# A change to a kernel

A Trainium2 kernel in Tile. Each change is traced through the code before it is run; then its result is given, and at the end why.

## The inputs

From the reference program:

~~~python
D_MODEL = 1024
BATCH = 1
SEQ = 512
DEPTH = 2
N_A = DEPTH // 2
N_B = DEPTH - N_A
EPS = 1e-6
D_FF = ((8 * D_MODEL + 3 * 256 - 1) // (3 * 256)) * 256
SSM_EXPAND = 2
D_INNER = SSM_EXPAND * D_MODEL
SSM_HEADDIM = 64
SSM_HEADS = D_INNER // SSM_HEADDIM
SSM_STATE = 128
SSM_GROUPS = 4
SSM_HPG = SSM_HEADS // SSM_GROUPS
CONV_W = 4
SSD_CHUNK = 256
D_XBC = D_INNER + 2 * SSM_GROUPS * SSM_STATE
D_SSM_IN = D_INNER + D_XBC + SSM_HEADS
NSA_HEADS = 16
NSA_KV_HEADS = 4
NSA_GROUP = NSA_HEADS // NSA_KV_HEADS
NSA_HEAD_DIM = 64
CMP_BLOCK = 32
CMP_STRIDE = 16
CMP_HIDDEN = 256
SEL_BLOCK = 64
N_SEL = 16
WINDOW = 512
Q_BLOCK = 128
N_BRANCH = 3
D_NSA_Q = NSA_HEADS * NSA_HEAD_DIM + NSA_HEADS * N_BRANCH
D_KV = 6 * NSA_KV_HEADS * NSA_HEAD_DIM
ROPE_THETA = 500000.0
ROT_DIMS = NSA_HEAD_DIM // 4
kernel_name = "yoco_mamba2_nsa_hybrid"
~~~

The reference program's inputs, by name, type and shape:

~~~text
x: float32 [1, 512, 1024]
c: float32 [1, 1024]
mod_w: float32 [2, 1024, 6144]
mod_b: float32 [2, 6144]
norm_pre_mix: float32 [2, 1024]
norm_post_mix: float32 [2, 1024]
norm_pre_ffn: float32 [2, 1024]
norm_post_ffn: float32 [2, 1024]
ffn_w_in: float32 [2, 1024, 5632]
ffn_w_out: float32 [2, 2816, 1024]
ssm_w_in: float32 [1, 1024, 5152]
ssm_conv_w: float32 [1, 4, 3072]
ssm_conv_b: float32 [1, 3072]
ssm_dt_bias: float32 [1, 32]
ssm_a_log: float32 [1, 32]
ssm_d: float32 [1, 32]
ssm_norm: float32 [1, 2048]
ssm_w_out: float32 [1, 2048, 1024]
kv_norm: float32 [1024]
kv_mod_w: float32 [1024, 2048]
kv_mod_b: float32 [2048]
w_kv: float32 [1024, 1536]
cmp_pos_k: float32 [32, 64]
cmp_w1_k: float32 [2048, 256]
cmp_w2_k: float32 [256, 64]
cmp_pos_v: float32 [32, 64]
cmp_w1_v: float32 [2048, 256]
cmp_w2_v: float32 [256, 64]
nsa_w_q: float32 [1, 1024, 1072]
nsa_w_o: float32 [1, 1024, 1024]
~~~

## The kernel

This version passes the check below. Parts that the changes do not touch are left out, as marked.

~~~python
from contextlib import ExitStack
import numpy as np
import concourse.bass as bass
import concourse.tile as tile
from concourse import mybir
from concourse._compat import with_exitstack
F32 = mybir.dt.float32
F32R = mybir.dt.float32r
BF16 = mybir.dt.bfloat16
I32 = mybir.dt.int32
AF = mybir.ActivationFunctionType
OP = mybir.AluOpType
AX = mybir.AxisListType
P = 128
S = 512
D = 1024
DFF = 2816
KD = D // P
KF = DFF // P
DI = 2048
KI = DI // P
EPS = 1e-6
NEG = -1.0e30
N_ACC = 2
MODS_SSM = (0, 0, 0, 4, 8)
MODS_FFN = (3, 4)
MODS_BEHIND = (40, 41, 42)
PLAIN = 5
FULL = [slice(0, S)]
HALVES = [slice(0, S // 2), slice(S // 2, S)]
def run(steps):
    for _ in steps:
        pass
class Weights:
    def __init__(self, kern, dram, start=0):
        self.kern, self.dram = kern, dram
        self.unit, self.skip, self.left = start // 8, start % 8, 0
        self.queue = []
    def prefetch(self):
        self.queue.append(self.kern.split_unit(self.dram[self.unit]))
        self.unit += 1
    def next(self, count=1):
        if self.left == 0:
            if not self.queue:
                self.prefetch()
            self.hi, self.lo = self.queue.pop(0)
            self.left, self.skip = 8 - self.skip, 0
        i = 8 - self.left
        self.left -= count
        assert self.left >= 0
        return (self.hi[:, i * P:(i + count) * P], self.lo[:, i * P:(i + count) * P])
    def held(self):
        assert self.left == 0
        hi, lo = self.kern.split_unit(self.dram[self.unit], held=True)
        self.unit += 1
        return [(hi[:, i * P:(i + 1) * P], lo[:, i * P:(i + 1) * P]) for i in range(8)]
class Late:
    def __init__(self, kern):
        self.kern, self.flat, self.made = kern, [], {}
    def add(self, x):
        self.flat.append(x)
    def __len__(self):
        return len(self.flat)
    def __getitem__(self, k):
        if k not in self.made:
            m = self.kern.big(dt=F32R)
            self.kern.split(m[:, 0], m[:, 1], self.flat[k])
            self.made[k] = (m[:, 0], m[:, 1])
        return self.made[k]
class Kernel:
    def __init__(self, ctx, tc, a):
        self.tc, self.nc, self.a = tc, tc.nc, a
        pool = lambda name, bufs=1, **kw: ctx.enter_context(tc.tile_pool(name=name, bufs=bufs, **kw))
        self.const = pool("const")
        self.rawp = pool("rawp", 4)
        self.wp = pool("wp", 6)
        self.t2 = pool("t2", 8)
        self.b4 = pool("b4", 33)
        self.small = pool("small", 2)
        self.psum = pool("psum", 3, space=bass.MemoryType.PSUM)
        self.dram = pool("dram", 1, space=bass.MemoryType.DRAM)
    def acc(self):
        return self.psum.tile([P, 512], F32, name="acc", bufs=N_ACC)
    def seg(self):
        return self.psum.tile([P, 512], F32, name="seg", bufs=6 - N_ACC)
    def banks(self, n, i=0):
        if n == 2:
            return [self.acc(), self.acc()] if i == 0 else [self.seg(), self.seg()]
        return [self.acc() for _ in range(min(n, N_ACC))] + [self.seg() for _ in range(n - N_ACC)]
    def mi(self):
        return self.psum.tile([P, 512], F32, name="mi", bufs=2)
    def tmp(self, shape=(P, 512), dt=F32):
        return self.t2.tile(list(shape), dt, name="t2")
    def big(self, shape=(P, 2, 512), dt=F32):
        return self.b4.tile(list(shape), dt, name="b4")
    def split(self, hi, lo, src, bias=None):
        nc = self.nc
        if bias is None:
            nc.scalar.activation(hi, src, AF.Copy)
            nc.vector.tensor_tensor(out=lo, in0=src, in1=hi.bitcast(F32), op=OP.subtract)
        else:
            nc.scalar.activation(hi, src, AF.Identity, bias=bias)
            nc.vector.scalar_tensor_tensor(out=lo, in0=src, scalar=bias, in1=hi.bitcast(F32),
                                           op0=OP.add, op1=OP.subtract)
    def split_unit(self, dram, held=False):
        nc = self.nc
        raw = self.rawp.tile([P, 1024], F32, name="raw")
        nc.sync.dma_start(raw, dram)
        if held:
            hi, lo = self.big((P, 1024), F32R), self.big((P, 1024), F32R)
        else:
            hi, lo = (self.wp.tile([P, 1024], F32R, name="w") for _ in range(2))
        self.split(hi, lo, raw)
        return hi, lo
    def mm3(self, ps, wh, wl, xh, xl, start, stop, more=False):
        nc = self.nc
        nc.tensor.matmul(ps, wh, xh, start=start, stop=False, skip_group_check=more)
        nc.tensor.matmul(ps, wh, xl, start=False, stop=False, skip_group_check=more)
        nc.tensor.matmul(ps, wl, xh, start=False, stop=stop, skip_group_check=more)
    def linear(self, weights, x, ps=None):
        ps = self.acc() if ps is None else ps
        for k, (xh, xl) in enumerate(x):
            wh, wl = weights.next()
            self.mm3(ps, wh, wl, xh, xl, k == 0, k == len(x) - 1)
        return ps
    def product(self, ps, x, w, start):
        for k in range(4):
            ks = slice(k * P, (k + 1) * P)
            self.mm3(ps, w[:, 0, ks], w[:, 1, ks], x[k][0], x[k][1], start and k == 0, k == 3, more=True)
    def factors(self, h, x, ks):
        nc = self.nc
# ... lines 132 to 135 left out
        for name, k0, sl in (("11", 0, HALVES[0]), ("21", 0, HALVES[1]), ("22", 4, HALVES[1]), ("12", 4, HALVES[0])):
            u[name] = self.tmp((P, 2, 256))
            for k, (hi, lo) in enumerate(part(k0, sl)):
                nc.vector.tensor_tensor(out=u[name][:, k], in0=hi.bitcast(F32), in1=lo.bitcast(F32), op=OP.add)
        s1, s2, s3 = (self.tmp((P, 2, 256)) for _ in range(3))
# ... lines 141 to 144 left out
        def done(name, s):
            t = self.big((P, 2, 2, 256), F32R)
            self.split(t[:, 0], t[:, 1], s)
            x.setdefault(name, []).extend((t[:, 0, k], t[:, 1, k]) for k in range(2))
# ... lines 149 to 153 left out
    def rights(self, dram, i):
        nc = self.nc
        xr, yr = (self.rawp.tile([P, 1024], F32, name="raw") for _ in range(2))
# ... lines 157 to 159 left out
        t1, t2, t3, t4 = (self.st.tile([P, 512], F32, name="st") for _ in range(4))
# ... lines 161 to 168 left out
    def seven(self, dram, units, x, done, first):
        nc = self.nc
        late = None
        for i in list(units) + [None]:
            if i is not None:
# ... lines 174 to 176 left out
                b1, b2, b3 = one[:, 0:256], two[:, 0:256], two[:, 256:512]
                self.product(b1, x["a11"], w["b11"](), True)
                nc.scalar.activation(pa[:, 0:256], b1, AF.Copy)
                self.product(b3, x["a12"], w["b21"](), True)
                nc.vector.tensor_tensor(out=pa[:, 0:256], in0=pa[:, 0:256], in1=b3, op=OP.add)
            if late is not None:
                j, lw, l1, l2, la, lb = late
                self.product(l1, x["s4"], lw["b22"](), False)
                self.product(l2, x["a22"], lw["t4"](), False)
                nc.vector.tensor_tensor(out=la[:, 256:512], in0=la[:, 256:512], in1=l2, op=OP.add)
                done(j, la, lb, l1)
                late = None
            if i is not None:
                self.product(b1, x["s2"], w["t2"](), False)
                nc.scalar.activation(pa[:, 256:512], b1, AF.Copy)
                self.product(b2, x["s3"], w["t3"](), True)
                self.product(b1, x["s1"], w["t1"](), False)
                nc.scalar.activation(pb, b1, AF.Copy)
                nc.vector.tensor_tensor(out=pb, in0=pb, in1=b2, op=OP.add)
                late = (i, w, b1, b2, pa, pb)
    def split_half(self, src):
        w = self.wp.tile([P, 2, 512], F32R, name="w")
        self.split(w[:, 0], w[:, 1], src)
        return w
    def linear_start(self, weights, x, count, parts):
        pss = self.banks(count)
        ws = [weights.held() for _ in range(count)]
        for sl in parts:
            for ps, w in zip(pss, ws):
                for k, (xh, xl) in enumerate(x):
                    self.mm3(ps[:, sl], w[k][0], w[k][1], xh[:, sl], xl[:, sl], k == 0, k == len(x) - 1)
        return pss
    def mod(self, n, behind=False):
        nc = self.nc
        raw = self.rawp.tile([P, 1024], F32, name="raw")
        nc.sync.dma_start(raw, self.a["mod"][n])
        i = nc.vector.scalar_tensor_tensor(out=raw, in0=raw, scalar=1.0, in1=self.cs, op0=OP.mult, op1=OP.mult,
                                           accum_out=self.modc[:, n:n + 1])
        if behind:
            self.tc.keep_in_program_order(i)
        nc.vector.tensor_tensor(out=self.modc[:, n:n + 1], in0=self.modc[:, n:n + 1],
                                in1=self.col("mod_b", n), op=OP.add)
    def mod_cols(self, first):
        return self.modc[:, first:first + KD]
    def col(self, name, i=0, n=1):
        o = VEC[name][0] + i
        return self.vec[:, o:o + n]
    def scale_cols(self, gain, mod0, plus):
        o = self.const.tile([P, KD], F32, name=f"sc_{gain[0]}_{gain[1]}")
        self.nc.vector.scalar_tensor_tensor(out=o, in0=self.mod_cols(mod0), scalar=float(plus),
                                            in1=self.col(gain[0], gain[1], KD), op0=OP.add, op1=OP.mult)
        return o
    def rsqrt(self, sums, n):
        nc = self.nc
        w = sums.shape[-1]
        v = self.small.tile([P, 4], F32, name="v")[:, 0:w]
        nc.vector.tensor_scalar(v, sums, -0.5 / n, -0.5 * EPS, op0=OP.mult, op1=OP.add)
        y0 = self.small.tile([P, 4], I32, name="y0")[:, 0:w]
        nc.vector.tensor_scalar(y0, v.bitcast(I32), -0.5, 519526879.0, op0=OP.mult, op1=OP.add)
        y = y0.bitcast(F32)
        t = self.small.tile([P, 4], F32, name="t")[:, 0:w]
        for i in range(3):
# ... lines 239 to 244 left out
            y2 = self.small.tile([P, 4], F32, name="y2")[:, 0:w]
# ... lines 246 to 248 left out
    def rstd(self, sums, n):
        nc = self.nc
        ps = self.mi()
        for t in range(4):
            nc.tensor.matmul(ps[:, t:t + 1], sums[:, t * P:(t + 1) * P], self.ones[:, 0:1], start=True, stop=True)
        y = self.rsqrt(ps[:, 0:4], n)
        ps = self.mi()
        for t in range(4):
            nc.tensor.transpose(ps[:, t * P:(t + 1) * P], y[:, t:t + 1].to_broadcast([P, P]), self.ident)
        return ps
    def unit_rows(self, x, out):
        nc = self.nc
        n = len(x)
        s = self.small.tile([P, 4], F32, name="sx", bufs=4)[:, 0:n]
# ... lines 263 to 274 left out
    def turned(self, xn, k, count=1):
        ps = self.mi()
        n = len(xn)
        for j in range(count):
            for t in range(n):
                at = (j * n + t) * P
                self.nc.tensor.transpose(ps[:, at:at + P], xn[t][:, (k + j) * P:(k + j + 1) * P], self.ident)
        return [ps[:, j * n * P:(j + 1) * n * P] for j in range(count)]
    def modulate(self, h, src, scale, shift, k, sl):
        nc = self.nc
        u = self.tmp((P, sl.stop - sl.start))
        if k % 2:
            nc.vector.tensor_scalar(u, src, scale[:, k:k + 1], shift[:, k:k + 1], op0=OP.mult, op1=OP.add)
        else:
            nc.scalar.activation(u, src, AF.Identity, scale=scale[:, k:k + 1], bias=shift[:, k:k + 1])
        self.split(h[k][0][:, sl], h[k][1][:, sl], u)
    def rows(self, cols):
        nc = self.nc
        o = self.big((P, D))
        for i in range(2):
            ps = self.mi()
            for j in range(4):
                nc.tensor.transpose(ps[:, j * P:(j + 1) * P], cols[:, 4 * i + j:4 * i + j + 1].to_broadcast([P, P]),
                                    self.ident)
            nc.scalar.activation(o[:, i * 512:(i + 1) * 512], ps, AF.Copy)
        return o
    def pairs(self, n):
        out = []
        for _ in range(n):
            t = self.big(dt=F32R)
            out.append((t[:, 0], t[:, 1]))
        return out
    def mm3_rows(self, ps, x, t, wh, wl, start, stop):
        nc = self.nc
        ts = slice(t * P, (t + 1) * P)
        nc.tensor.matmul(ps, x[0][:, ts], wh, start=start, stop=False)
        nc.tensor.matmul(ps, x[0][:, ts], wl, start=False, stop=False)
        nc.tensor.matmul(ps, x[1][:, ts], wh, start=False, stop=stop)
    def project_out(self, dram, x, x_src, gain, x_dst, first=None, after=None, mods=(), held=(), nk=None, at=None):
        nc = self.nc
        nk = nk or len(x)
        row = self.rows(gain)
        sq = self.small.tile([P, 2, 4], F32, name="sq")
        yg = [None] * 4
        def evacuate(ps, t, c):
            junk = self.tmp()
            nc.scalar.activation(junk, ps, AF.Square, accum_out=sq[:, c, t:t + 1])
            if yg[t] is None:
                yg[t] = self.big((P, D))
            cs = slice(512 * c, 512 * c + 512)
            nc.vector.tensor_tensor(out=yg[t][:, cs], in0=ps, in1=row[:, cs], op=OP.mult)
        cols = [0, 1]
        if first is not None:
# ... lines 328 to 330 left out
            for k in range(nk):
                wh, wl = weights.next(4)
                if at is not None and k in at:
                    at[k]()
                for t in range(4):
                    self.mm3_rows(pss[t], x[k], t, wh, wl, k == 0, k == nk - 1)
# ... lines 337 to 342 left out
        for i in range(2):
            if first is not None:
                weights = Weights(self, dram, 4 * nk)
            elif i == 0:
                held += [self.split_unit(dram[k], held=True) for k in range(len(held), nk)]
            ts = [2 * i, 2 * i + 1]
            pss = self.banks(2, i) if first is not None else self.banks(4, i)
            apart = nk if held else 6
            kept = []
            for k in range(nk):
                for ci, c in enumerate(cols):
                    if held:
                        wh, wl = (w[:, 512 * c:512 * c + 512] for w in held[k])
                    else:
                        wh, wl = weights.next(4)
                    if k >= nk - apart:
                        kept.append((k, ci, wh, wl))
                        continue
                    for t in ts:
                        self.mm3_rows(pss[2 * ci + t - ts[0]], x[k], t, wh, wl, k == 0, k == nk - 1)
            for t in ts:
                for k, ci, wh, wl in kept:
                    self.mm3_rows(pss[2 * ci + t - ts[0]], x[k], t, wh, wl, k == 0, k == nk - 1)
                for ci, c in enumerate(cols):
                    evacuate(pss[2 * ci + t - ts[0]], t, c)
            for part in ([t] for t in ts) if after is None else [ts]:
                lo, hi = part[0], part[-1] + 1
                s = self.small.tile([P, 2], F32, name="s")[:, 0:hi - lo]
                nc.vector.tensor_tensor(out=s, in0=sq[:, 0, lo:hi], in1=sq[:, 1, lo:hi], op=OP.add)
                rs = self.rsqrt(s, D)
                for t in part:
                    for cs in [slice(0, D)] if after is not None else [slice(0, 512), slice(512, D)]:
                        nc.vector.scalar_tensor_tensor(out=xin[t][:, cs], in0=yg[t][:, cs], scalar=rs[:, t - lo:t - lo + 1],
                                                       in1=xin[t][:, cs], op0=OP.mult, op1=OP.add)
# ... lines 377 to 381 left out
    def constants(self, places, name):
        t = self.big((P, sum(n for _, n in places.values())))
        self.nc.sync.dma_start(t, self.a[name])
        return lambda key: t[:, places[key][0]:places[key][0] + places[key][1]]
    def load_x(self, src):
        out = []
        for t in range(4):
            out.append(self.big((P, D)))
            self.nc.sync.dma_start(out[t], src[t])
        return out
    def x_scratch(self, name):
        return self.dram.tile([4, P, D], F32, name=name)
    def run(self, out):
        nc = self.nc
        a = self.a
        self.vec = self.const.tile([P, NVEC], F32, name="vec")
        self.modc = self.const.tile([P, 112], F32, name="modc")
        self.ident = self.const.tile([P, P], F32, name="ident")
        self.identb = self.const.tile([P, P], BF16, name="identb")
        self.ones = self.const.tile([P, P], F32, name="ones")
        crow = self.rawp.tile([P, D], F32, name="raw")[0:1]
# ... lines 403 to 407 left out
        nc.gpsimd.memset(self.ones, 1.0)
        nc.vector.tensor_copy(out=self.identb, in_=self.ident)
        for i in range(2):
            ps = self.mi()
            nc.tensor.matmul(ps, self.ones[0:1, :], crow[:, i * 512:(i + 1) * 512], start=True, stop=True)
            nc.scalar.activation(self.cs[:, i * 512:(i + 1) * 512], ps, AF.Silu)
        xa, xb, xc = (self.x_scratch(n) for n in ("xa", "xb", "xc"))
# ... lines 415 to 418 left out
    def before(self, gain, mod0, keep=None):
        h, scales = [], []
        def after(xn, sl):
            if not h:
                h.extend(self.pairs(KD))
                scales.append(self.scale_cols(gain, mod0 + 8, 1.0))
            scale = scales[0]
            for k in range(0, KD, 2):
                src = self.turned(xn, k, 2)
                for j in range(2):
                    self.modulate(h, src[j], scale, self.mod_cols(mod0), k + j, sl)
                    if keep is not None:
                        self.nc.scalar.activation(keep[k + j][:, sl], src[j], AF.Copy)
        return h, after
    def ffn(self, i, h, x_src, x_dst):
# ... lines 434 to 441 left out
        for f in range(KF):
# ... lines 443 to 447 left out
            self.split(m[:, 0], m[:, 1], s)
            mid.append((m[:, 0], m[:, 1]))
            if f >= start:
                for j in mods[(f - start) * each:(f - start + 1) * each]:
# ... lines 452 to 456 left out
        h, after = self.before(("kv_norm", 0), 96, keep)
        self.project_out(self.a["ffn_out0"], mid, x_src, gain, x_dst, first, after)
        return h, keep
    def ffn_seven(self, win, h, pss, x_src, x_dst):
# ... lines 461 to 463 left out
        def tile(f):
            if f % 2 == 0:
                flat.append(self.big())
            return flat[f // 2][:, f % 2]
        def start(f, pa, pb):
            s = self.tmp()
            nc.scalar.activation(s, pa, AF.Silu)
            m = tile(f)
            nc.vector.tensor_tensor(out=m, in0=s, in1=pb, op=OP.mult)
            mid.add(m)
        es = ExitStack()
        self.st = es.enter_context(self.tc.tile_pool(name="seven", bufs=5))
# ... lines 476 to 499 left out
        def done(i, a, b, b1):
            nc.scalar.activation(a, a, AF.Silu)
            m = tile(i // 2)
            nc.vector.tensor_tensor(out=m[:, 0:256], in0=a[:, 0:256], in1=b1, op=OP.mult)
            nc.vector.tensor_tensor(out=m[:, 256:512], in0=a[:, 256:512], in1=b, op=OP.mult)
            mid.add(m)
# ... lines 506 to 509 left out
    def conv(self, ps, j):
        nc = self.nc
        t = self.tmp()
        nc.scalar.activation(t, ps, AF.Identity, scale=self.col("conv_w", 3 * 24 + j), bias=self.col("conv_b", j))
        for i in (1, 2, 3):
            nc.vector.scalar_tensor_tensor(out=t[:, i:S], in0=ps[:, 0:S - i], scalar=self.col("conv_w", (3 - i) * 24 + j),
                                           in1=t[:, i:S], op0=OP.mult, op1=OP.add)
        return t
    def steps(self, ps, c):
# ... lines 519 to 539 left out
        dt = self.keep.tile([P, 4, 32], F32, name="dt")
        nc.vector.scalar_tensor_tensor(out=dt.rearrange("p b h -> p (b h)"), in0=p, scalar=2.0, in1=m,
                                       op0=OP.mult, op1=OP.add)
        al = self.keep.tile([P, 32], F32, name="al")
# ... lines 544 to 553 left out
        yield
        self.tc.keep_in_program_order(nc.tensor.matmul(v[:, 0:4:2], tri, da[:, 0:4:2], start=True, stop=True))
        nc.tensor.matmul(v[:, 1:4:2], tri, da[:, 1:4:2], start=True, stop=False)
        nc.tensor.matmul(v[:, 1:4:2], self.ones, da[:, 0:4:2], start=False, stop=True)
        nc.tensor.matmul(last, self.ones, da[:, 0], start=True, stop=False)
        nc.tensor.matmul(last, self.ones, da[:, 1], start=False, stop=True)
        acs = self.tmp((P, 4, 32))
        nc.vector.tensor_copy(out=acs, in_=v)
        self.nacs = self.keep.tile([P, 4, 32], F32, name="nacs")
        nc.vector.tensor_scalar(self.nacs, acs, -1.0, None, op0=OP.mult)
        self.tdt = self.keep.tile([P, 2, 32], F32, name="tdt")
# ... lines 565 to 569 left out
        for b in range(4):
            nc.tensor.transpose(pt[0:32, b * P:(b + 1) * P], acs[:, b], self.ident)
        at = self.tmp((32, 512))
        nc.scalar.activation(at, pt[0:32, :], AF.Copy)
        self.acsd = self.dram.tile([32, S], F32, name="acsd")
        nc.sync.dma_start(self.acsd, at)
        self.dt = dt
    def mamba(self, x, x_src, x_dst):
        nc = self.nc
        with ExitStack() as es:
            self.keep = es.enter_context(self.tc.tile_pool(name="ssm", bufs=1))
# ... lines 581 to 585 left out
            scale = self.const.tile([P, KD], F32, name="sc_first")
            pss = self.banks(6)
            for k in range(KD):
                self.mod(k)
# ... lines 590 to 597 left out
            def split_two(g, i):
                for u in yn[g][2 * i:2 * i + 2]:
                    m = self.big(dt=F32R)
                    self.split(m[:, 0], m[:, 1], u)
                    xo.append((m[:, 0], m[:, 1]))
            mods = range(16, 24)
            for g in range(4):
# ... lines 605 to 608 left out
                if g == 0:
                    with self.tc.manual_schedule(engines={mybir.EngineType.Activation}):
# ... lines 611 to 618 left out
                        w.prefetch()
                        ts.append(self.conv(self.linear(w, h), tiles[5]))
                        for i in range(6):
                            nc.scalar.activation(u[i], ts[i], AF.Silu)
                        z = [self.big(), self.big()]
                        w.prefetch()
                        zs.append(self.gate(w, h, z[0][:, 0]))
                        w.prefetch()
                        run(steps)
                        zs.append(self.gate(w, h, z[0][:, 1], self.seg()))
                        zs.append(self.gate(w, h, z[1][:, 0], self.seg()))
                else:
                    for i in range(6):
# ... lines 632 to 639 left out
                out, end = self.ssd(g, u[0], u[1], u[2:], w, h, c, zs, 2 if g < 3 else 0)
                yn.append(out)
                ends.append(end)
            def last():
                split_two(3, 0)
                split_two(3, 1)
            gain = self.scale_cols(("post_mix", 0), 16, 0.0)
            h, after = self.before(("pre_ffn", 0), 24)
            self.project_out(self.a["ssm_out"], xo, x_src, gain, x_dst, self.banks(4), after, range(24, 40), nk=KI,
                             at={2: ends.pop(), 6: last})
        return h
    def gate(self, w, h, out, ps=None):
        ps = self.linear(w, h, ps)
        self.nc.scalar.activation(out, ps, AF.Silu)
        return out
    def exponents(self, hd, c):
        nc = self.nc
        e = self.big((P, 768))
        nc.sync.dma_start(e[:, 0:512], self.acsd[hd:hd + 1, :].to_broadcast([P, 512]))
        v = e[:, 0:512].rearrange("p (k b l) -> p k b l", k=2, b=2)
        mask = c("mask_t")[:, None, :].to_broadcast([P, 2, P])
        nc.gpsimd.tensor_tensor(out=e[:, 512:768].rearrange("p (k l) -> p k l", k=2), in0=v[:, :, 1], in1=mask,
                                op=OP.add)
        nc.gpsimd.tensor_tensor(out=v[:, :, 0], in0=v[:, :, 0], in1=mask, op=OP.add)
        return e
    def ssd(self, g, bt, ct, xs, w, h, c, zs, ahead):
# ... lines 666 to 674 left out
        for k in range(2):
            nc.tensor.matmul(ps[:, k * 256:(k + 1) * 256], bt[:, k * 256:k * 256 + P], ct[:, k * 256:(k + 1) * 256],
                             start=True, stop=True)
        nc.scalar.activation(cb[:, 0:512], ps, AF.Copy)
        ps = self.mi()
        for k in range(2):
            nc.tensor.matmul(ps[:, k * P:(k + 1) * P], bt[:, k * 256 + P:(k + 1) * 256],
                             ct[:, k * 256 + P:(k + 1) * 256], start=True, stop=True)
        for k in range(2):
            nc.tensor.transpose(ps[:, 256 + k * P:256 + (k + 1) * P], bt[:, k * P:(k + 1) * P], self.ident)
# ... lines 685 to 689 left out
        for b in range(4):
# ... lines 691 to 693 left out
            v = ps.rearrange("p (h d) -> p h d", d=64)
            hs = slice(8 * g, 8 * g + 8)
            nc.vector.tensor_tensor(out=xd[b // 2][:, b % 2].rearrange("p (h d) -> p h d", d=64), in0=v,
                                    in1=self.dt[:, b, hs, None].to_broadcast([P, 8, 64]), op=OP.mult)
# ... lines 698 to 705 left out
        ssq = self.small.tile([P, 512], F32, name="ssq")
        out = []
        for j in range(4):
# ... lines 709 to 711 left out
            if j == 3:
                if not zs[j:]:
                    w.prefetch()
                for _ in range(ahead):
                    w.prefetch()
            for i, m in enumerate(now):
                hd = 8 * g + 2 * j + i
                for at, n, b in ((0, 256, 0), (256, 256, 2), (512, 128, 1), (640, 128, 3)):
                    nc.scalar.activation(m[:, at:at + n], m[:, at:at + n], AF.Exp, bias=self.nacs[:, b, hd:hd + 1])
                nc.vector.tensor_tensor(out=m, in0=m, in1=cb, op=OP.mult)
                mh.append(m)
            py = self.mi()
            with self.tc.manual_schedule(engines={mybir.EngineType.PE}):
                for k in range(2):
                    for i in (1, 0):
                        hc = (2 * j + i) * 64
                        nc.tensor.matmul(py[64 * i:64 * i + 64, k * 256:(k + 1) * 256], xd[k][:, 0, hc:hc + 64],
                                         mh[i][:, k * 256:(k + 1) * 256], start=True, stop=False)
                    for i in (1, 0):
                        hc = (2 * j + i) * 64
                        nc.tensor.matmul(py[64 * i:64 * i + 64, k * 256 + P:(k + 1) * 256], xd[k][:, 1, hc:hc + 64],
                                         mh[i][:, 512 + k * P:512 + (k + 1) * P], start=False, stop=True)
            pi = self.mi()
            nc.tensor.matmul(pi[:, 0:256], st[:, j * P:(j + 1) * P], ct[:, 256:512], start=True, stop=True)
            nc.vector.tensor_tensor(out=ea[:, j], in0=ea[:, j], in1=pi[:, 0:256], op=OP.mult)
            if j % 2 == 0:
# ... lines 738 to 746 left out
            if j:
                nc.vector.tensor_tensor(out=ssq, in0=ssq, in1=sq, op=OP.add)
            out.append(y)
        def end():
            rs = self.rstd(ssq, 512)
            for j in range(4):
                nc.vector.scalar_tensor_tensor(out=out[j], in0=out[j], scalar=self.col("ssm_norm", 4 * g + j), in1=rs,
                                               op0=OP.mult, op1=OP.mult)
# ... lines 755 to 771 left out
    def compress_in(self, ps, t, t2):
        nc = self.nc
        d = self.tmp((P, 2, 256))
        nc.scalar.activation(d, ps.rearrange("p (i two) -> p two i", two=2), AF.Copy)
        for i in range(2):
            for par in range(2):
                nc.sync.dma_start(t2[64 * par:64 * par + 64, 2 * t + i], d[64 * i:64 * i + 64, par])
# ... lines 779 to 792 left out
    def compress(self, blocks, which, c):
        nc = self.nc
        weights = Weights(self, self.a["cmp1_" + which])
        ps = self.mi()
        for r, (hi, lo) in enumerate(blocks):
            wh, wl = weights.next(2)
            self.mm3(ps[:, 0:256], hi, lo, wh, wl, r == 0, r == 15)
# ... lines 800 to 802 left out
        for b in range(2):
            nc.tensor.matmul(ps[:, b * P:(b + 1) * P], hid[:, b * P:(b + 1) * P], c("add_pe"), start=True, stop=True)
        ht = self.tmp((P, 2, P))
        nc.scalar.activation(ht.rearrange("p a b -> p (a b)"), ps[:, 0:256], AF.Silu)
        return ht
    def nsa(self, came, x_src, x_dst):
        nc = self.nc
        hk, xt = came
        with ExitStack() as es:
            keep = self.keep = es.enter_context(self.tc.tile_pool(name="att", bufs=1))
            c = self.constants(CST_A, "cst_a")
            self.mask_q = keep.tile([P, P], BF16, name="mask_q")
            nc.vector.tensor_copy(out=self.mask_q, in_=c("mask_q"))
            rot = self.big()
            self.cos, self.sin = rot[:, 0], rot[:, 1]
            nc.sync.dma_start(self.cos, self.a["cos"])
            nc.sync.dma_start(self.sin, self.a["sin"])
            w2 = keep.tile([P, 2, 192], F32, name="w2")
            nc.sync.dma_start(w2, self.a["cmp2"])
            kc = keep.tile([P, 4, 64], F32, name="kc")
# ... lines 823 to 831 left out
            ks = [[self.big(dt=F32R) for _ in range(2)] for _ in range(4)]
            for br in range(2):
                for t in range(2):
                    def spread(hl, br=br, t=t):
                        for i in range(2):
                            for part in range(2):
                                for half in range(2):
                                    nc.sync.dma_start(ks[2 * t + i][part][64 * half:64 * half + 64, br].bitcast(F32),
                                                      hl[64 * i:64 * i + 64, part].bitcast(F32))
                    run(self.rope(tile(), 1.0, self.tmp(), spread))
            blocks = {which: self.compress_blocks(t2[which], which) for which in "kv"}
            pv = self.banks(4)
            for k in range(KD):
                wh, wl = w.next(4)
                for b in range(4):
                    bs = slice(b * P, (b + 1) * P)
                    self.mm3(pv[b], hk[k][0][:, bs], hk[k][1][:, bs], wh, wl, k == 0, k == KD - 1)
            vt = []
            for b in range(4):
                if b % 2 == 0:
                    v2 = self.big()
                nc.scalar.activation(v2[:, b % 2], pv[b], AF.Copy)
                vt.append(v2[:, b % 2])
            scale = self.scale_cols(("pre_mix", 8), 48 + 8, 1.0)
            h = self.pairs(KD)
            for k in range(KD):
                self.modulate(h, xt[k], scale, self.mod_cols(48), k, FULL[0])
            w = Weights(self, self.a["q"])
            ps = self.linear(w, h)
            gt = self.tmp((64, 512))
            nc.scalar.activation(gt, ps[0:64], AF.Copy)
            ps = self.mi()
            for b in range(4):
                nc.tensor.transpose(ps[:, b * 64:(b + 1) * 64], gt[:, b * P:(b + 1) * P], self.ident[0:64, 0:64])
            gates = keep.tile([P, 4, 64], F32, name="gates")
            nc.vector.tensor_scalar(gates.rearrange("p a b -> p (a b)"), ps[:, 0:256], -80.0, None, op0=OP.max)
            nc.scalar.activation(gates, gates, AF.Exp, scale=-1.0)
            nc.vector.tensor_scalar(gates, gates, 1.0, None, op0=OP.add)
            nc.vector.reciprocal(gates, gates)
            flats = {}
            def queries(t):
                if t % 2 == 0:
                    flats[t // 2] = self.big()
                ps = self.acc()
                for k, (xh, xl) in enumerate(h):
                    wh, wl = w.next()
                    self.mm3(ps, wh, wl, xh, xl, k == 0, k == KD - 1)
                    yield
                yield from self.rope(ps, 0.125, flats[t // 2][:, t % 2], lambda hl: qs.update({t: hl}))
            qs = {}
            run(queries(0))
            ht = {}
            for which in "kv":
                ht[which] = self.compress(blocks[which], which, c)
            w.prefetch()
            ps = self.mi()
            for b in range(2):
                nc.tensor.matmul(ps[:, 0:P], w2[:, b, 0:P], ht["k"][:, b], start=b == 0, stop=b == 1)
            v = ps[:, 0:P].rearrange("p (h c) -> p h c", c=32)
            for i in range(2):
                nc.vector.tensor_copy(out=kc[64 * i:64 * i + 64, :, 32 * i:32 * i + 32], in_=v[64 * i:64 * i + 64])
            vc = self.big((P, 4, 2, P))
            nc.gpsimd.memset(vc, 0.0)
            rep = self.big((P, 2, 4, 4, 32))
            for b in range(2):
                nc.vector.tensor_copy(out=rep[:, b], in_=ht["v"][:, b].rearrange("p (h c) -> p h c", c=32)[:, :, None, :]
                                      .to_broadcast([P, 4, 4, 32]))
            ps = self.mi()
            for kv in range(4):
                for b in range(2):
                    nc.tensor.matmul(ps[:, 64 * kv:64 * kv + 64], rep[:, b, kv].rearrange("p a c -> p (a c)"),
                                     w2[:, b, P:192], start=b == 0, stop=b == 1)
            v = ps[:, 0:256].rearrange("p (h d) -> p h d", d=64)
            for j in range(4):
                nc.vector.tensor_copy(out=vc[32 * j:32 * j + 32, :, j // 2, 64 * (j % 2):64 * (j % 2) + 64],
                                      in_=v[32 * j:32 * j + 32])
            order = (3, 2, 1, 0)
            fills = {3: 1, 2: 1, 1: 2, 0: 5}
            units = [(t, b) for t in range(8) for b in order]
            o, pos, pcs, p, held = [], {}, {}, {}, []
            def av(t, b):
                if b == order[0]:
                    pos[t] = self.acc()
                self.weigh(pos[t], p.pop((t, b)), vt, t, b, b == order[0])
                if b == order[-1]:
                    nc.tensor.matmul(pos[t], vc[:, t // 2, t % 2], pcs[t // 2], start=False, stop=True,
                                     skip_group_check=True)
                    m = self.big(dt=F32R)
                    self.split(m[:, 0], m[:, 1], pos.pop(t))
                    o.append((m[:, 0], m[:, 1]))
            with self.tc.manual_schedule(engines={mybir.EngineType.PE, mybir.EngineType.Activation}):
                w.prefetch()
                p[0, order[0]] = self.scores(qs[0], ks[0], 0, order[0])
                fill, behind, small = queries(1), iter(()), iter(())
                for _ in range(KD + 1):
                    next(fill)
                self.normalise(p[0, order[0]], gates, 0, order[0])
                for n, (t, b) in enumerate(units):
                    if b == order[0]:
                        behind, fill = fill, queries(t + 2) if t + 2 < 8 else iter(())
                        if t % 2 == 0:
                            pcs[t // 2] = self.tmp()
                            small = self.compressed(flats[t // 2], kc[:, t // 2], gates, t // 2, c, pcs[t // 2])
                    nxt = units[n + 1] if n + 1 < len(units) else None
                    if nxt is not None:
                        p[nxt] = self.scores(qs[nxt[0]], ks[nxt[0] // 2], nxt[0], nxt[1])
                    if b == order[0]:
                        next(behind, None)
                    done = self.turn_over(p[t, b], b, 0)
                    if n:
                        av(*units[n - 1])
                    done += self.turn_over(p[t, b], b, 1)
                    p[t, b]["w"] = done
                    for _ in range(fills[b]):
                        next(fill, None)
                    if nxt is not None:
                        self.normalise(p[nxt], gates, *nxt)
                    if t + 3 < 8 and b == order[1]:
                        w.prefetch()
                    if (t, b) in ((6, 2), (7, 3), (7, 1)):
                        held.append(self.split_unit(self.a["o"][len(held)]))
                    next(behind, None)
                    next(small, None)
                    if b == order[0]:
                        next(small, None)
                av(*units[-1])
            gain = self.scale_cols(("post_mix", 8), 48 + 16, 0.0)
            h, after = self.before(("pre_ffn", 8), 48 + 24)
            self.project_out(self.a["o"], o, x_src, gain, x_dst, after=after, held=held)
        return h
    def compressed(self, flat, kc, gates, kv, c, o):
        nc = self.nc
        add = c("cmp_add").rearrange("p (b c) -> p b c", c=32)
        ok = c("cmp_ok").rearrange("p (b c) -> p b c", c=32)
        ps = self.mi()
        for b in range(4):
            for i in range(2):
                nc.tensor.matmul(ps[:, b * P + 64 * i:b * P + 64 * i + 64], flat[:, i, b * P:(b + 1) * P], kc,
                                 start=True, stop=True)
        s = self.tmp((P, 4, 4, 32))
        sv = s.rearrange("p b h c -> p (b h) c")
        pv = ps.rearrange("p (b h c) -> p b h c", b=4, h=4)
        nc.vector.tensor_tensor(out=s, in0=pv, in1=add[:, :, None, :].to_broadcast([P, 4, 4, 32]), op=OP.add)
        yield
        m = self.small.tile([P, 16], F32, name="cm")
        nc.vector.tensor_reduce(m, sv, axis=AX.X, op=OP.max)
        nc.vector.tensor_tensor(out=sv, in0=sv, in1=m[:, :, None].to_broadcast([P, 16, 32]), op=OP.subtract)
        yield
        nc.scalar.activation(s, s, AF.Exp)
        nc.vector.tensor_tensor(out=s, in0=s, in1=ok[:, :, None, :].to_broadcast([P, 4, 4, 32]), op=OP.mult)
        yield
        d = self.small.tile([P, 4, 4], F32, name="cd")
        dv = d.rearrange("p b h -> p (b h)")
        nc.vector.tensor_reduce(dv, sv, axis=AX.X, op=OP.add)
        nc.vector.tensor_scalar(dv, dv, 1.0, None, op0=OP.max)
        nc.vector.reciprocal(dv, dv)
        nc.vector.tensor_tensor(out=d, in0=d, in1=gates[:, :, 12 * kv:12 * kv + 12:3], op=OP.mult)
        nc.vector.tensor_tensor(out=sv, in0=sv, in1=dv[:, :, None].to_broadcast([P, 16, 32]), op=OP.mult)
        yield
        ps = self.mi()
        for b in range(4):
            nc.tensor.transpose(ps[:, b * P:(b + 1) * P], s[:, b].rearrange("p h c -> p (h c)"), self.ident)
        nc.scalar.activation(o, ps, AF.Copy)
    def scores(self, q, ks, t, b):
        nc = self.nc
        n = (b + 1) * P
        bs = slice(b * P, n)
        both = b < 2
        nm = self.small.tile([P, 4], F32, name="nm", bufs=4)
        d = self.small.tile([P, 4], F32, name="d", bufs=4)
        if both:
            pt = self.big((P, 4, n))
            p = [pt[:, i] for i in range(4)]
        else:
            pt = [self.big((P, 2, n)) for _ in range(2)]
            p = [pt[i // 2][:, i % 2] for i in range(4)]
        for br in range(1 if both else 2):
            banks = [self.seg(), self.seg()]
            for n_pass, (x, y) in enumerate(((0, 0), (0, 1), (1, 0))):
                for i in range(2):
                    at = slice(64 * i, 64 * i + 64)
                    if both:
                        v, k = banks[i][:, 0:2 * n].rearrange("p (r k) -> p r k", r=2), ks[y][at, :, 0:n]
                    else:
                        v, k = banks[i][:, 0:n], ks[y][at, br, 0:n]
                    nc.tensor.matmul(v, q[at, x, bs], k, start=n_pass == 0, stop=False, skip_group_check=True)
            for i in range(2):
                for r in range(2 if both else 1):
                    nc.tensor.matmul(banks[i][:, (r + 1) * n - P:(r + 1) * n], self.identb, self.mask_q, start=False,
                                     stop=True, skip_group_check=True)
            for i in range(2):
                per = 2 if both else 1
                o = 2 * i + br
                nc.vector.tensor_reduce(nm[:, o:o + per], banks[i][:, 0:per * n].rearrange("p (r k) -> p r k", k=n),
                                        axis=AX.X, op=OP.max, negate=True)
                for r in range(per):
                    nc.scalar.activation(p[o + r], banks[i][:, r * n:(r + 1) * n], AF.Exp, bias=nm[:, o + r:o + r + 1],
                                         accum_out=d[:, o + r:o + r + 1])
        return {"p": p, "d": d}
    def normalise(self, unit, gates, t, b):
        nc = self.nc
        d = unit["d"]
        nc.vector.reciprocal(d, d)
        g = gates[:, b, 6 * t:6 * t + 6].rearrange("p (i r) -> p i r", r=3)[:, :, 1:3]
        nc.vector.tensor_tensor(out=d.rearrange("p (i r) -> p i r", r=2), in0=d.rearrange("p (i r) -> p i r", r=2),
                                in1=g, op=OP.mult)
        for i, p in enumerate(unit["p"]):
            nc.vector.tensor_scalar(p, p, d[:, i:i + 1], None, op0=OP.mult)
    def turn_over(self, unit, b, part):
        nc = self.nc
        n = (b + 1) * P
        per = {0: 4, 1: 2}.get(b, 1)
        if b == 0:
            js = [] if part else [0]
        else:
            js = range(2 // per * part, 2 // per * (part + 1))
        out = []
        if b and part == 0 or b == 0 and part == 0:
            unit["wt"] = [self.big((P, 4, n))] if b < 2 else [self.big((P, 2, n)) for _ in range(2)]
        wt = unit["wt"]
        w = [wt[0][:, i] for i in range(4)] if b < 2 else [wt[i // 2][:, i % 2] for i in range(4)]
        for j in js:
            ps = self.mi()
            for i in range(per):
                for a in range(b + 1):
                    nc.tensor.transpose(ps[:, i * n + a * P:i * n + (a + 1) * P],
                                        unit["p"][j * per + i][:, a * P:(a + 1) * P], self.ident)
            o = wt[0][:, j * per:(j + 1) * per].rearrange("p i k -> p (i k)") if b < 2 else w[j]
            if part or b == 0:
                nc.scalar.activation(o, ps[:, 0:per * n], AF.Copy)
            else:
                nc.vector.tensor_copy(out=o, in_=ps[:, 0:per * n])
            out += w[j * per:(j + 1) * per]
        return out
    def weigh(self, po, unit, vt, t, b, first):
        bs = slice(b * P, (b + 1) * P)
        kv = t // 2
        for r in range(2):
            for a in range(b + 1):
                for i in range(2):
                    self.nc.tensor.matmul(po[64 * i:64 * i + 64, bs],
                                          vt[a][:, r * 256 + kv * 64:r * 256 + kv * 64 + 64],
                                          unit["w"][2 * i + r][:, a * P:(a + 1) * P],
                                          start=first and r == 0 and a == 0, stop=True,
                                          skip_group_check=True)
@with_exitstack
def trunk(ctx, tc, a, out):
    Kernel(ctx, tc, a).run(out)
ROT_SWAP = list(range(8, 16)) + list(range(0, 8)) + list(range(16, 32))
def _places(items):
    at, o = {}, 0
    for name, n in items:
        at[name] = (o, n)
        o += n
    return at, o
VEC, NVEC = _places([("mod_b", 112), ("pre_mix", 16), ("post_mix", 16), ("pre_ffn", 16), ("post_ffn", 16),
                     ("kv_norm", 8), ("conv_w", 96), ("conv_b", 24), ("ssm_norm", 16), ("ssm_d", 16),
                     ("dt_bias", 1), ("pe_k", 16), ("pe_v", 16)])
CST_M, _ = _places([("tri", 128), ("mask_t", 128)])
CST_A, _ = _places([("mask_q", 128), ("add_pe", 128), ("cmp_add", 128), ("cmp_ok", 128)])
def _constants():
    i = np.arange(P)
    t = i[:, None, None] + P * np.arange(4)[None, :, None]
    cc = np.arange(32)[None, None, :]
    ok = ((16 * cc + 31 <= t) & (cc < 31)).reshape(P, 128)
    m = [i[:, None] <= i[None, :], np.where(i[:, None] <= i[None, :], 0.0, NEG)]
    q = [np.where(i[None, :] <= i[:, None], 0.0, NEG), np.eye(P) + (i[:, None] == 31), np.where(ok, 0.0, NEG), ok]
    m, q = (np.concatenate([np.asarray(v, np.float32) for v in x], 1) for x in (m, q))
    half = 8
    inv = np.float32(500000.0) ** (-np.arange(half, dtype=np.float32) / np.float32(half))
    ang = np.arange(S, dtype=np.float32)[None, :] * inv.astype(np.float32)[:, None]
    cos, sin = np.ones((64, S), np.float32), np.zeros((64, S), np.float32)
    cos[0:8] = cos[8:16] = np.cos(ang)
    sin[8:16] = np.sin(ang)
    sin[0:8] = -np.sin(ang)
    return np.eye(P, dtype=np.float32), m, q, np.concatenate([cos, cos]), np.concatenate([sin, sin])
def _cols(v):
    return np.ascontiguousarray(v).reshape(-1, P).T
def _blocks(w, order):
    k, n = w.shape
    b = w.reshape(k // P, P, n // P, P).transpose(0, 2, 1, 3)
    i = np.array(order)
    b = b[i[:, 0], i[:, 1]]
    return np.ascontiguousarray(b.reshape(-1, 8, P, P).transpose(0, 2, 1, 3)).reshape(-1, P, 8 * P)
def _plain(w, tiles=None):
    k, n = w.shape[0] // P, w.shape[1] // P
    return _blocks(w, [(i, j) for j in (range(n) if tiles is None else tiles) for i in range(k)])
def _halves(w):
    return _blocks(w, [(k, n) for c in range(2) for k in range(w.shape[0] // P) for n in range(4 * c, 4 * c + 4)])
def _rows(w, width):
    k, n = w.shape
    per = 1024 // n
    return np.ascontiguousarray(w.reshape(k // P // per, per, P, n).transpose(0, 2, 1, 3)).reshape(-1, P, 1024)
def prepare(i):
    g = {k: np.asarray(v) for k, v in i.items()}
    r = {"c": g["c"], "a_log": g["ssm_a_log"].reshape(1, 32)}
    r["x"] = g["x"][0].reshape(4, P, D)
    r["mod"] = np.concatenate([g["mod_w"][0].T, g["mod_w"][1].T, g["kv_mod_w"].T]).reshape(112, P, D)
    vec = [_cols(g["mod_b"].reshape(-1)), _cols(g["kv_mod_b"])]
    for n in ("norm_pre_mix", "norm_post_mix", "norm_pre_ffn", "norm_post_ffn", "kv_norm"):
        vec.append(_cols(g[n].reshape(-1)))
    vec += [_cols(g["ssm_conv_w"][0].reshape(-1)), _cols(g["ssm_conv_b"][0]), _cols(g["ssm_norm"][0])]
    vec += [_cols(np.repeat(g["ssm_d"][0], 64)), np.tile(g["ssm_dt_bias"][0], 4)[:, None]]
    for n in "kv":
        vec.append(g["cmp_pos_" + n].reshape(16, P).T)
    r["vec"] = np.ascontiguousarray(np.concatenate(vec, 1))
    r["ident"], r["cst_m"], r["cst_a"], r["cos"], r["sin"] = _constants()
    w = g["ssm_w_in"][0]
    z, xbc, dt = w[:, :DI], w[:, DI:DI + 3072], w[:, DI + 3072:]
    w = np.concatenate([np.tile(dt, (1, 4)), z, xbc], 1)
    tiles = [0]
    for q in range(4):
        tiles += [17 + 16 + q, 17 + 20 + q] + [17 + 4 * q + j for j in range(4)] + [1 + 4 * q + j for j in range(4)]
    r["ssm_in"] = _blocks(w, [(k, n) for k in range(KD) for n in tiles[:6]]
                          + [(k, n) for n in tiles[6:] for k in range(KD)])
    r["ssm_out"] = _halves(g["ssm_w_out"][0])
    for j in range(2):
        n = PLAIN if j else KF
        order = [(k, t) for f in range(n) for t in (f, KF + f) for k in range(KD)]
        order += [(k, t) for f in range(n, KF) for h in range(2) for t in (f, KF + f) for k in range(4 * h, 4 * h + 4)]
        r[f"ffn_in{j}"] = _blocks(g["ffn_w_in"][j], order)
        r[f"ffn_out{j}"] = _halves(g["ffn_w_out"][j])
    w = g["w_kv"]
    k = _plain(w, [0, 1, 2, 3, 4, 5, 8, 9])
    v = _rows(np.concatenate([w[:, 768:1024], w[:, 1280:1536]], 1), 512)
    r["kv"] = np.concatenate([k, v])
    w = g["nsa_w_q"][0]
    gate = w[:, D:]
    r["q"] = _plain(np.concatenate([gate, gate, gate[:, :32], w[:, :D]], 1))
    r["o"] = _blocks(g["nsa_w_o"][0], [(k, n) for k in range(KD) for n in range(KD)])
    for n in "kv":
        r["cmp1_" + n] = _rows(g["cmp_w1_" + n], 256)
    w2 = np.concatenate([g["cmp_w2_k"], g["cmp_w2_k"], g["cmp_w2_v"]], 1)
    r["cmp2"] = np.ascontiguousarray(w2.reshape(2, P, 192).transpose(1, 0, 2))
    return {k: np.ascontiguousarray(v) for k, v in r.items()}
def kernel(**inputs):
    import concourse.bacc as bacc
    from concourse.bass_utils import run_bass_kernel_spmd
    arrays = {f"in_{k}_dram": v for k, v in prepare(inputs).items()}
    nc = bacc.Bacc("TRN2", target_bir_lowering=False, num_devices=1)
    a = {k[3:-5]: nc.dram_tensor(k, v.shape, F32, kind="ExternalInput").ap() for k, v in arrays.items()}
    out = nc.dram_tensor("out_0_dram", (4, P, D), F32, kind="ExternalOutput").ap()
    with tile.TileContext(nc) as tc:
        trunk(tc, a, out)
    r = run_bass_kernel_spmd(nc, [arrays], core_ids=[0])
    return np.asarray(r.results[0]["out_0_dram"]).reshape(1, S, D)
~~~

## The check

Each version is built for the chip and then run in the instruction-level simulator with its race detector on. The run must end, and the outputs must be finite and agree with the reference within bounds. A version can fail by a data race, a semaphore race, a deadlock, NaN or inf, wrong values, a read of memory that it has not written, or a refusal by the build. The simulator fills memory that was never written with NaN and refuses most reads of bytes that still belong to an earlier tile. Tile gives a tile its slot at its first write; tiles of one tag take their slots in the order in which the code first writes them, while other ready work may be reordered; a deadlock over slots is found when the kernel is built.

## Change 1, to the kernel above

~~~diff
--- before.py
+++ after.py
@@ -1005,8 +1005,10 @@
         else:
             pt = [self.big((P, 2, n)) for _ in range(2)]
             p = [pt[i // 2][:, i % 2] for i in range(4)]
+        todo = []
         for br in range(1 if both else 2):
             banks = [self.seg(), self.seg()]
+            todo.append(banks)
             for n_pass, (x, y) in enumerate(((0, 0), (0, 1), (1, 0))):
                 for i in range(2):
                     at = slice(64 * i, 64 * i + 64)
@@ -1015,10 +1017,12 @@
                     else:
                         v, k = banks[i][:, 0:n], ks[y][at, br, 0:n]
                     nc.tensor.matmul(v, q[at, x, bs], k, start=n_pass == 0, stop=False, skip_group_check=True)
+        for banks in todo:
             for i in range(2):
                 for r in range(2 if both else 1):
                     nc.tensor.matmul(banks[i][:, (r + 1) * n - P:(r + 1) * n], self.identb, self.mask_q, start=False,
                                      stop=True, skip_group_check=True)
+        for br, banks in enumerate(todo):
             for i in range(2):
                 per = 2 if both else 1
                 o = 2 * i + br
~~~

### Trace

1. The diff, all inside `scores`.
- Hunk 1: adds the list `todo` and appends each branch's `banks` (two `seg` PSUM tiles).
- Hunk 2: ends the first `br` loop after the score matmuls; the mask matmuls (`self.identb`, `self.mask_q`) move to `for banks in todo`; the `tensor_reduce` and `Exp` readers move to `for br, banks in enumerate(todo)`. It touches tag `seg`, `nm`, `d`, `b4`. No instruction is added or removed.

2. Case `both` (b = 0, 1). `range(1)` gives one branch, `todo` has one entry, and `br` is 0 in the third loop. The emitted order is identical to the old one.

3. Case b = 3, 2. The old PE order was scores(br0), mask(br0), scores(br1), mask(br1). The new order is scores(br0), scores(br1), mask(br0), mask(br1), then the readers. `br` from `enumerate(todo)` runs 0, 1, so `o = 2 * i + br` gives 0, 2 then 1, 3, with `per = 1`. `banks` is rebound by each loop, so br0's readers take br0's tiles. For b = 3, n = 512: mask columns 384:512, reduce over 0:512. For b = 2, n = 384: mask 256:384. The indices match the old code.

4. Slots. `seg` has `bufs=6 - N_ACC` = 4; with `acc` 2 and `mi` 2 this makes 8 banks. The old code could proceed with 2 `seg` slots; the new code needs 4 live, because br0's release follows its mask matmul, which now follows br1's first writes on PE inside `manual_schedule`. Are four free, and is anything else holding `seg`?
- `pv = self.banks(4)` takes two `acc` and two `seg`. Its readers `nc.scalar.activation(v2[:, b % 2], pv[b], AF.Copy)` come before the loop and depend on nothing from it.
- In the loop, `queries` and `av` use `self.acc()`; `compressed` and `turn_over` use `self.mi()`. The lines of `rope` are left out.

5. The units by hand, order (3, 2, 1, 0).
- scores(0,3): tiles A, B (br0), C, D (br1), four slots.
- n = 0, scores(0,2): E, F need the slots of released tiles; A, B go after reduce and Exp of br0 of (0,3). G, H need C, D. All those readers were written in the previous call and need only the mask matmuls, which are earlier on PE.
- n = 1, scores(0,1): two tiles, waiting on E, F readers. n = 2, scores(0,0): two tiles, waiting on G, H readers.
- n = 3, scores(1,3): four tiles, waiting on the readers of (0,1) and (0,0), both earlier calls.
- Last: n = 30 calls scores(7,0); n = 31 has `nxt = None`.
Every slot wait points to a reader of an earlier call, and peak demand equals 4.

6. Can those readers be stuck behind the waiting PE instruction? A reader needs `nm` and `d` slots (`bufs=4`) and `pt` from `b4`. Their writers keep the same relative order on ACT and DVE: reduce and Exp for br0 i = 0, 1, then br1 i = 0, 1. First writes of `pt[0]`, `pt[1]` occur at o = 0 and o = 2, as before. The only reordering is br1's six score matmuls passing br0's two mask matmuls, and between these no other instruction is written. The wait of a br0 Exp for a `b4` slot is not new: the old order built with br0's Exp followed directly by br1's work. The one new edge is br0 readers after br1's slot grant, and step 5 shows that grant depends on earlier calls only. No cycle forms.

7. Accumulation bits. br1's `start=n_pass == 0` matmuls now land between br0's scores and br0's `start=False` mask. Do they clear br0's bits? The Trainium skill, PSUM — Partial Sum Buffer, states that a first matmul clears bits only in the 2 KiB bank holding its output. Each `seg` tile is `[P, 512]` F32, a whole bank, and four live tiles hold four banks. The mask still adds onto set bits in columns n − 128:n.

8. Row tiles. i = 0 uses partitions 0:64, i = 1 uses 64:128. The same page warns that different row tiles writing one bank collide. Scores for i = 0 and i = 1 go to different banks in both branches. The full-array mask into br0's banks used to follow the last half-array matmuls into those banks directly; now six matmuls to other banks lie between. For br1, two mask matmuls now lie between. Neither pairing is tighter than before, and the Trainium skill, TensorE: Matmul & The Clock Gate, states that matmuls start and end in program order.

9. Readers. Each reduce and Exp is still written after the mask matmul on its bank, so Tile's dependency tracking orders them, including the DVE and ACT pair on one bank. No operand is new.

10. Weighing. The riskiest change is four `seg` tiles live at once, a possible slot deadlock at build. It is closed by `bufs=6 - N_ACC` = 4, provided nothing else holds `seg` in the loop, which the printed lines support. Values and indices are unchanged. The forecast is that the version passes.

Verdict before the run: it passes the check (chance of passing: 88 in 100).

### Result

The version passed the check.

## Why change 1 passed

A near version failed with a data race:

~~~text
PsumBankConflict: PSUM bank conflict (core 0): PE WRITE(seg_7652) and the earlier PE WRITE(seg_7652) both use PSUM bank 4, partitions 0-31, and nothing orders them: the earlier instruction is PE instruction #4085 and engine PE is only synchronized with PE instructions through #4078. PSUM collision: two Tensor Engine matmuls from different row tiles (stationary operands at SBUF partitions 0 and 64, tiling mode 64x128) write the same PSUM bank quadrant (partitions 0-127 and 0-127) without ordering. The PE array runs different row tiles of one tiling mode concurrently; on trn2 this is NRT error 1004 (PSUM_COLLISION) at 4 or more fp32 columns per matmul and silently wrong sums at 1-2 columns.
[cut]
~~~

From that version to this one:

~~~diff
--- before.py
+++ after.py
@@ -1006,6 +1006,8 @@
             pt = [self.big((P, 2, n)) for _ in range(2)]
             p = [pt[i // 2][:, i % 2] for i in range(4)]
+        todo = []
         for br in range(1 if both else 2):
             banks = [self.seg(), self.seg()]
+            todo.append(banks)
             for n_pass, (x, y) in enumerate(((0, 0), (0, 1), (1, 0))):
                 for i in range(2):
@@ -1016,10 +1018,10 @@
                         v, k = banks[i][:, 0:n], ks[y][at, br, 0:n]
                     nc.tensor.matmul(v, q[at, x, bs], k, start=n_pass == 0, stop=False, skip_group_check=True)
-            for r in range(2 if both else 1):
-                for s in range(2):
-                    for i in range(2):
-                        at = slice(64 * (i ^ s), 64 * (i ^ s) + 64)
-                        nc.tensor.matmul(banks[i][:, (r + 1) * n - P:(r + 1) * n], self.identb[at], self.mask_q[at],
-                                         start=False, stop=s == 1, skip_group_check=True)
+        for banks in todo:
+            for i in range(2):
+                for r in range(2 if both else 1):
+                    nc.tensor.matmul(banks[i][:, (r + 1) * n - P:(r + 1) * n], self.identb, self.mask_q, start=False,
+                                     stop=True, skip_group_check=True)
+        for br, banks in enumerate(todo):
             for i in range(2):
                 per = 2 if both else 1
~~~

The change makes four `seg` tiles live at once for b = 3 and 2, and moves the mask matmuls behind the second branch's six score matmuls. `bufs=6 - N_ACC` gives exactly 4 slots, and the build found no slot deadlock.

The other fragile place is the mask itself. The Trainium skill, PSUM — Partial Sum Buffer, states that writes from different row tiles of one tiling mode into one bank and quadrant collide; the message gives the same rule. Here `banks[i]` takes half-array matmuls only from `slice(64 * i, 64 * i + 64)`, and the moved mask keeps the whole `self.identb, self.mask_q`, so no `seg` tile receives both 64-row tiles.

The near version used `self.identb[at]` with `64 * (i ^ s)`: `banks[0]` gets rows from partition 0 at s = 0 and from 64 at s = 1, `banks[1]` the reverse. That matches "partitions 0 and 64, tiling mode 64x128" on `seg_7652`, bank 4. The pair is likely an s = 1 mask matmul and an earlier matmul of the other half, #4085. At 128 columns or more each, the message's error 1004 case applies.

A full-array mask after a half-array matmul into one bank stands in the passing kernel too; it is outside the quoted rule, and the check does not run it on a chip.

The trace in hindsight. The forecast was right. One sentence of step 6 is false as written: "The only reordering" holds for the PE queue alone, since the old code wrote br0's `tensor_reduce` and `Exp` between br0's mask and br1's scores, and br1's score and mask matmuls are now written before them. Steps 4 and 5 decided it: four live `seg` tiles against 4 slots, each wait pointing to an earlier call. Step 4 rested partly on the left-out `rope`, and step 6 on the old order having built; the result settles that no slot cycle forms at build. Step 8 found the line the near version broke, one bank per row tile. Its closing appeal to "start and end in program order" is not the protection: the message shows two row-tile matmuls on the same PE queue colliding. Separate banks and the unsliced mask operands carry that step.

To carry over. When matmuls into a PSUM tile are moved or regrouped, count the tiles of that tag live at once against `bufs`, and list per bank the start partitions of the stationary operands: two row tiles of one tiling mode writing one bank are not kept apart by queue order.
